# A change to a kernel

A Trainium2 kernel in Tile for eight cores. Each change is traced through the code before it is run; then its result is given, and at the end why.

## The inputs

From the reference program:

~~~python
D_MODEL = 1024
BATCH = 1
SEQ = 512
DEPTH = 1
HEAD_DIM = 64
ATT_Q_HEADS = 8
ATT_KV_HEADS = 2
ATT_GROUP = ATT_Q_HEADS // ATT_KV_HEADS
WINDOW = 128
ROPE_THETA = 10000.0
SGU_HEADS = 8
SGU_CHUNK = 128
ATT_WIDTH = ATT_Q_HEADS * HEAD_DIM
KV_WIDTH = ATT_KV_HEADS * HEAD_DIM
SGU_WIDTH = SGU_HEADS * HEAD_DIM
MIX_WIDTH = ATT_WIDTH + SGU_WIDTH
IN_COLS = ATT_WIDTH + 2 * KV_WIDTH + 2 * SGU_WIDTH
SPLITS = (ATT_WIDTH, ATT_WIDTH + KV_WIDTH, ATT_WIDTH + 2 * KV_WIDTH,
          ATT_WIDTH + 2 * KV_WIDTH + SGU_WIDTH)
PEER_HEADS = 8
PEER_N_KEYS = 128
PEER_N_EXPERTS = PEER_N_KEYS * PEER_N_KEYS
PEER_TOPK = 16
PEER_QDIM = 256
PEER_TOKEN_BLOCK = 128
EPS = 1e-6
kernel_name = "hybrid_sgu_swa_sink_peer_block"
_drawn_inputs = setup_float32
def setup_float32(seed: int = 0) -> dict:
    key = jax.random.key(0)
    ks = jax.random.split(key, 24)
    f32 = jnp.float32
    L, D = DEPTH, D_MODEL
    nrm = lambda k, shape, s: jax.random.normal(k, shape, f32) * s
    gain = lambda k, shape: 1.0 + 0.05 * jax.random.normal(k, shape, f32)
    return {
        "x": jax.random.normal(ks[0], (BATCH, SEQ, D), f32),
        "c": jax.random.normal(ks[1], (BATCH, D), f32),
        "w_ada": nrm(ks[2], (L, D, 6 * D), 0.5 * D ** -0.5),
        "b_ada": nrm(ks[3], (L, 6 * D), 0.02),
        "g_pre_mix": gain(ks[4], (L, D)),
        "g_post_mix": gain(ks[5], (L, D)),
        "g_pre_ffn": gain(ks[6], (L, D)),
        "g_post_ffn": gain(ks[7], (L, D)),
        "w_in": nrm(ks[8], (L, D, IN_COLS), D ** -0.5),
        "w_s": nrm(ks[9], (L, SGU_HEADS, SGU_CHUNK, SGU_CHUNK), SGU_CHUNK ** -0.5),
        "b_s": 1.0 + nrm(ks[10], (L, SGU_HEADS, SGU_CHUNK), 0.02),
        "sgu_ln_g": gain(ks[11], (L, SGU_HEADS, HEAD_DIM)),
        "sgu_ln_b": nrm(ks[12], (L, SGU_HEADS, HEAD_DIM), 0.02),
        "sinks": nrm(ks[13], (L, ATT_Q_HEADS), 0.5),
        "g_att_out": gain(ks[14], (L, ATT_WIDTH)),
        "g_sgu_out": gain(ks[15], (L, SGU_WIDTH)),
        "w_out": nrm(ks[16], (L, MIX_WIDTH, D), MIX_WIDTH ** -0.5),
        "w_query": nrm(ks[17], (L, D, PEER_HEADS * PEER_QDIM), D ** -0.5),
        "sub_keys": nrm(ks[18], (L, PEER_HEADS, 2, PEER_N_KEYS, PEER_QDIM // 2), (PEER_QDIM // 2) ** -0.5),
        "expert_down": nrm(ks[19], (L, PEER_N_EXPERTS, D), D ** -0.5),
        "expert_up": nrm(ks[20], (L, PEER_N_EXPERTS, D), PEER_HEADS ** -0.5),
    }
def setup_float32(seed=0):
    import zlib
    import numpy as np
    out = dict(_drawn_inputs(seed))
    spreads = {}
    factors = {'g_post_ffn': 4.131, 'b_s': 3.058, 'sgu_ln_b': 3.895, 'sinks': 7.413}
    for name, (base, spread) in spreads.items():
        noise = np.random.default_rng([zlib.crc32(name.encode()), seed]).standard_normal(out[name].shape)
        drawn = base * np.exp(spread * noise) if base else spread * noise
        out[name] = __import__('jax').numpy.asarray(drawn.astype(out[name].dtype))
    for name, factor in factors.items():
        out[name] = (out[name] * factor).astype(out[name].dtype)
    return out
def setup_inputs():
    return {k: jnp.asarray(v).astype(jnp.bfloat16) for k, v in setup_float32(0).items()}
~~~

## The kernel

This version passes the check below.

~~~python
import numpy as np
from contextlib import ExitStack
import concourse.bass as bass
from concourse import mybir
from concourse.kernels.custom_comms.mesh import tile_mesh_allgather_device, tile_mesh_alltoall_device
BF = mybir.dt.bfloat16
F32 = mybir.dt.float32
F16 = mybir.dt.float16
U32 = mybir.dt.uint32
ALU = mybir.AluOpType
AF = mybir.ActivationFunctionType
AX = mybir.AxisListType
ET = mybir.EngineType
GRP = [list(range(8))]
EPS = 1e-6
def input_shard_spec():
    e = ("core_a", "core_b", "hbm")
    return {
        "w_ada": (None, e, None),
        "c": (None, e),
        "w_s": (None, e, None, None),
        "b_s": (None, e, None),
        "sgu_ln_g": (None, e, None),
        "sgu_ln_b": (None, e, None),
        "sinks": (None, e),
        "expert_down": (None, e, None),
        "expert_up": (None, e, None),
    }
def _const_f32():
    inv = 10000.0 ** (-np.arange(32, dtype=np.float32) / 32)
    ang = np.arange(512, dtype=np.float32)[:, None] * inv[None, :].astype(np.float32)
    cs = np.stack([np.cos(ang), np.sin(ang)], 1).astype(np.float32)
    return cs.reshape(4, 128, 2, 32).transpose(1, 2, 0, 3).reshape(128, 256)
def _const_bf():
    ident = np.eye(128, dtype=np.float32)
    iota = np.broadcast_to(np.arange(128, dtype=np.float32), (128, 128))
    q = np.arange(128)[:, None]
    k = np.arange(256)[None, :] - 128
    diff = q - k
    valid = (diff >= 0) & (diff < 128)
    m1 = np.where(valid, 0.0, -1e30)
    m0 = np.where(valid & (k >= 0), 0.0, -1e30)
    triu = (np.arange(128)[:, None] <= np.arange(128)[None, :]).astype(np.float32)
    bones = np.zeros((128, 128), np.float32)
    bones[:64, :64] = 1.0 / 512
    bones[64:, 64:] = 1.0 / 512
    ones = np.full((128, 128), 1.0 / 1024, np.float32)
    sel = np.zeros((128, 16), np.float32)
    sel[np.arange(128), np.arange(128) % 16] = 1.0
    return np.concatenate([ident, iota, triu, bones, ones, sel, m0, m1, m1], axis=1)
def kernel(tc, ins, outs):
    with tc.manual_schedule(engines={ET.PE, ET.Activation, ET.DVE, ET.SP}):
        _body(tc, ins, outs)
def _body(tc, ins, outs):
    import ml_dtypes
    nc = tc.nc
    V, S, P, T = nc.vector, nc.scalar, nc.gpsimd, nc.tensor
    SP = nc.sync
    cf_d = nc.inline_tensor(_const_f32(), name="cf_tab")
    cb_d = nc.inline_tensor(_const_bf().astype(ml_dtypes.bfloat16), name="cb_tab")
    e1d = nc.dram_tensor("e1d", [8, 64, 128], F32)
    NM2 = 10
    NW4 = 24
    with ExitStack() as ctx:
        cp = ctx.enter_context(tc.sbuf_pool(name="cp", bufs=1))
        wp = ctx.enter_context(tc.sbuf_pool(name="wp", bufs=1))
        pt = ctx.enter_context(tc.psum_pool(name="pt", bufs=2))
        pb = ctx.enter_context(tc.psum_pool(name="pb", bufs=2))
        mctx = ExitStack()
        pm = mctx.enter_context(tc.psum_pool(name="pm", bufs=1))
        def w4(shape, dt, name):
            return wp.tile(shape, dt, name=name, tag="w4", bufs=NW4)
        def m2(shape, dt, name):
            return wp.tile(shape, dt, name=name, tag="m2", bufs=NM2)
        def m1_(shape, dt, name):
            return wp.tile(shape, dt, name=name, tag="m1", bufs=7)
        def bank(shape, dt=F32, name="bk"):
            return pb.tile(shape, dt, name=name, tag="b")
        def tbank(shape, dt=F32, name="tk"):
            return pt.tile(shape, dt, name=name, tag="t")
        gtile = cp.tile([1, 16], F32, name="gtile")
        gate_n = [0]
        def gate(src):
            j = gate_n[0]
            gate_n[0] += 1
            SP.dma_start(out=gtile[0:1, j:j + 1], in_=src)
        pid = SP.partition_id()
        vpid = V.partition_id()
        NCB = 128 * 5 + 16 + 768
        rows = cp.tile([96, 128], BF, name="rows")
        cb = cp.tile([128, NCB], BF, name="cb")
        cf = cp.tile([128, 256], F32, name="cf")
        wadv = ins["w_ada"][0]
        P.dma_start(out=cb[:, 0:656], in_=cb_d[:, 0:656])
        P.dma_start(out=rows[0:48, :], in_=ins["b_ada"][0].rearrange("(r c) -> r c", c=128))
        cpt = cp.tile([128, 1], BF, name="cpt")
        S.dma_start(out=cpt[:], in_=ins["c"][0].unsqueeze(1))
        wada1 = w4([128, 2048], BF, "wada1")
        S.dma_start(out=wada1[:], in_=wadv[:, 0:2048])
        xall = wp.tile([128, 4, 1024], BF, name="xall", tag="xall", bufs=1)
        for hf in range(2):
            S.dma_start(out=xall[:, 2 * hf:2 * hf + 2], in_=ins["x"][0].rearrange("(b p) d -> p b d", p=128)[:, 2 * hf:2 * hf + 2])
        xt = [xall[:, b] for b in range(4)]
        win = wp.tile([128, 8, 320], BF, name="win")
        wv = ins["w_in"][0].rearrange("(k p) c -> p k c", p=128)
        def ld_win(j, b):
            off = (pid // 4) * 64 + b if j in (1, 2) else pid * 64 + b
            SP.dma_start(out=win[:, :, j * 64:(j + 1) * 64], in_=wv[:, :, bass.ds(off, 64)])
        for i, nm in enumerate(("g_pre_mix", "g_post_mix", "g_pre_ffn", "g_post_ffn")):
            P.dma_start(out=rows[48 + 8 * i:56 + 8 * i, :], in_=ins[nm][0].rearrange("(r c) -> r c", c=128))
        P.dma_start(out=rows[80:88, 0:64], in_=ins["g_att_out"][0].rearrange("(r c) -> r c", c=64))
        P.dma_start(out=rows[80:88, 64:128], in_=ins["g_sgu_out"][0].rearrange("(r c) -> r c", c=64))
        identb = cb[:, 0:128]
        iota = cb[:, 128:256]
        triu = cb[:, 256:384]
        bones = cb[:, 384:512]
        onesb = cb[:, 512:640]
        sel16 = cb[:, 640:656]
        masks = [cb[:, 656:1168], cb[:, 912:1424]]
        epst = cp.tile([128, 1], F32, name="epst")
        mh = cp.tile([128, 4], F32, name="mh")
        dm = cp.tile([128, 2], F32, name="dm")
        V.memset(epst[:], EPS)
        V.memset(mh[:], -0.5)
        V.memset(dm[:, 0:1], 1.0)
        kT = wp.tile([64, 5, 128], F16, name="kT")
        V.memset(kT[:, 0, :], 0.0)
        def preload(func):
            S.activation(dm[:, 1:2], dm[:, 0:1], func)
        wz = cp.tile([128, 512], BF, name="wz")
        V.memset(wz[:], 0.0)
        def warm(n, where=None):
            t = (where or bank)([128, 512], name="warm")
            for _ in range(n):
                T.matmul(t[:], lhsT=wz[:, 0:128], rhs=wz[:], start=True, stop=True)
        ce = cp.tile([128, 1], F32, name="ce")
        ca = cp.tile([128, 1], F32, name="ca")
        cc = cp.tile([128, 2], F16, name="cc")
        preload(AF.Exp)
        S.activation(ce[:], cpt[:], AF.Exp, scale=-1.0)
        preload(AF.Gelu)
        V.tensor_scalar(ce[:], ce[:], 1.0, None, op0=ALU.add)
        V.reciprocal(ce[:], ce[:])
        V.tensor_tensor(out=ca[:], in0=ce[:], in1=cpt[:], op=ALU.mult)
        V.tensor_copy(cc[:, 0:1], ca[:])
        V.tensor_tensor(out=cc[:, 1:2], in0=ca[:], in1=cc[:, 0:1], op=ALU.subtract)
        def ada(w, n, nm):
            pm_ = tbank([128, n, 2], name="pmod" + nm)
            for f in range(n):
                T.matmul(pm_[:, f, :], lhsT=w[f // 16][:, f % 16 * 128:(f % 16 + 1) * 128], rhs=cc[:], start=True, stop=True)
            mine = cp.tile([128, n], F32, name="mymod" + nm)
            V.tensor_reduce(mine[:], pm_[:], axis=AX.X, op=ALU.add)
            allm = cp.tile([128, 8, n], F32, name="modg" + nm)
            tile_mesh_allgather_device(tc, allm[:], mine[:], "R P F -> S P R F", replica_groups=GRP, stream="ada" + nm)
            return allm, mine
        modg1, mine1 = ada([wada1], 16, "1")
        warm(7)
        gate(mine1[0:1, 0:1])
        for j, b in ((0, 0), (1, 512), (2, 640), (3, 768), (4, 1280)):
            ld_win(j, b)
        SP.dma_start(out=cf[:], in_=cf_d[:])
        SP.dma_start(out=cb[:, 656:1424], in_=cb_d[:, 656:1424])
        wsn = cp.tile([128, 128], BF, name="wsn")
        SP.dma_start(out=wsn[:], in_=ins["w_s"][0, 0])
        bs_b = cp.tile([128, 1], BF, name="bs_b")
        SP.dma_start(out=bs_b[:], in_=ins["b_s"][0, 0].unsqueeze(1))
        lng = cp.tile([128, 64], BF, name="lng")
        lnb = cp.tile([128, 64], BF, name="lnb")
        snk_b = cp.tile([128, 1], BF, name="snk_b")
        SP.dma_start(out=lng[:], in_=ins["sgu_ln_g"][0].to_broadcast([128, 64]))
        SP.dma_start(out=lnb[:], in_=ins["sgu_ln_b"][0].to_broadcast([128, 64]))
        SP.dma_start(out=snk_b[:], in_=ins["sinks"][:, :].to_broadcast([128, 1]))
        edv = ins["expert_down"][0].rearrange("(i j) d -> j i d", j=128)
        ed_st = {}
        def ld_ed(i2):
            ed_st[i2] = w4([128, 2, 1024], BF, f"ed{i2}")
            for a in range(2):
                SP.dma_start(out=ed_st[i2][:, a, :], in_=edv[:, 2 * i2 + a, :])
        edT = {}
        fillq = list(range(16))
        def fill(n, eng, where=None):
            for _ in range(n):
                i = fillq.pop(0)
                if i % 2 == 0:
                    edT[i // 2] = w4([128, 2, 8, 128], BF, f"edT{i // 2}")
                p8 = (where or (tbank if i % 2 else bank))([128, 8, 128], BF, name=f"pe{i}")
                for k in range(8):
                    T.transpose(p8[:, k, :], ed_st[i // 2][:, i % 2, k * 128:(k + 1) * 128], identb)
                d = edT[i // 2][:, i % 2]
                if eng == "V":
                    V.tensor_copy(d, p8[:])
                elif eng == "S":
                    S.copy(d, p8[:])
                else:
                    late.append((d, p8))
        late = []
        def evac():
            for d, p8 in late:
                S.copy(d, p8[:])
            late.clear()
        def xbank(shape, dt=F32, name="xk"):
            return pm.tile(shape, dt, name=name, tag="fx", bufs=2)
        wada2 = []
        for q in range(2):
            t = w4([128, 2048], BF, f"wada2{q}")
            SP.dma_start(out=t[:], in_=wadv[:, 2048 + q * 2048:4096 + q * 2048])
            wada2.append(t)
        ld_ed(0)
        ld_ed(1)
        ld_ed(2)
        ld_ed(3)
        wo = []
        def ld_wo(h2_):
            t = w4([128, 2, 1024], BF, f"wo{h2_}")
            for a in range(2):
                SP.dma_start(out=t[a * 64:(a + 1) * 64, :, :],
                             in_=ins["w_out"][0][a * 512 + h2_ * 128:a * 512 + h2_ * 128 + 128, :].rearrange("(h p) d -> p h d", p=64))
            wo.append(t)
        ld_wo(0)
        ld_wo(1)
        xT = []
        for half in range(2):
            xT.append(w4([128, 4, 512], BF, f"xT{half}"))
        ss = cp.tile([128, 4], F32, name="ss")
        identf = cp.tile([128, 128], F32, name="identf")
        identh = cp.tile([128, 128], F16, name="identh")
        ii = cp.tile([128, 64], F32, name="ii")
        junk = m2([128, 1024], BF, "junk")
        vT = cp.tile([128, 88], F32, name="vT")
        def rowsT():
            ps = tbank([128, 88], BF, name="pv")
            T.transpose(ps[:], rows[0:88, :], identb[0:88, 0:88])
            V.tensor_copy(vT[:], ps[:])
        def xblock(b):
            S.activation(junk[:], xt[b], AF.Square, accum_out=ss[:, b:b + 1])
            p8 = tbank([128, 8, 128], BF, name=f"px{b}")
            for k in range(8):
                T.transpose(p8[:, k, :], xt[b][:, k * 128:(k + 1) * 128], identb)
            for hf in range(2):
                (S.copy if b == 3 else V.tensor_copy)(xT[hf][:, :, b * 128:(b + 1) * 128], p8[:, hf * 4:hf * 4 + 4, :])
        xblock(0)
        xblock(1)
        rowsT()
        warm(3)
        gpm, gqm, gpf, gqf, gout = (vT[:, 48 + 8 * i:56 + 8 * i] for i in range(5))
        mod1 = cp.tile([128, 16], F32, name="mod1")
        V.tensor_reduce(mod1[:], modg1[:].rearrange("p r f -> p f r"), axis=AX.X, op=ALU.add)
        V.tensor_tensor(out=mod1[:], in0=mod1[:], in1=vT[:, 0:16], op=ALU.add)
        sh1, sc1 = mod1[:, 0:8], mod1[:, 8:16]
        a1 = cp.tile([128, 8], F32, name="a1")
        V.scalar_tensor_tensor(a1[:], sc1, 1.0, gpm, op0=ALU.add, op1=ALU.mult)
        shh = cp.tile([128, 8, 2], F16, name="shh")
        V.tensor_copy(shh[:], sh1.unsqueeze(2).to_broadcast([128, 8, 2]))
        xblock(2)
        xblock(3)
        msq = cp.tile([128, 4], F32, name="msq")
        r = cp.tile([128, 4], F32, name="r")
        V.tensor_scalar(msq[:], ss[:], 1.0 / 1024, EPS, op0=ALU.mult, op1=ALU.add)
        P.tensor_tensor(out=r[:], in0=msq[:], in1=mh[:], op=ALU.pow)
        ctr = cp.tile([128, 4, 32], F32, name="ctr")
        strr = cp.tile([128, 4, 32], F32, name="strr")
        P.tensor_tensor(out=ctr[:], in0=cf[:, 0:128].rearrange("p (b f) -> p b f", b=4), in1=r[:].unsqueeze(2).to_broadcast([128, 4, 32]), op=ALU.mult)
        P.tensor_tensor(out=strr[:], in0=cf[:, 128:256].rearrange("p (b f) -> p b f", b=4), in1=r[:].unsqueeze(2).to_broadcast([128, 4, 32]), op=ALU.mult)
        wd = wp.tile([128, 8, 320], F16, name="wd")
        for k in range(8):
            if k in (2, 5):
                S.activation(wd[:, k, :], win[:, k, :], AF.Copy, scale=a1[:, k:k + 1])
            else:
                V.tensor_scalar(wd[:, k, :], win[:, k, :], a1[:, k:k + 1], None, op0=ALU.mult)
        rin = cp.tile([128, 4], F32, name="rin")
        rin2 = cp.tile([128, 4, 2], F16, name="rin2")
        V.tensor_tensor(out=rin[:], in0=msq[:], in1=r[:], op=ALU.mult)
        V.tensor_copy(identh[:], identb)
        V.tensor_copy(rin2[:, :, 0], rin[:])
        V.tensor_tensor(out=rin2[:, :, 1], in0=rin[:], in1=rin2[:, :, 0], op=ALU.subtract)
        V.tensor_copy(identf[:], identb)
        V.tensor_tensor(out=ii[:], in0=identb[:, 0:64], in1=identb[:, 64:128], op=ALU.add)
        bs = cp.tile([128, 1], F32, name="bs")
        V.tensor_copy(bs[:], bs_b[:])
        ppq = xbank([128, 4, 128], name="ppq")
        ppv = pm.tile([128, 2, 512], F32, name="ppv")
        def pv_(b):
            return ppv[:, b // 2, b % 2 * 192:b % 2 * 192 + 192]
        warm(2)
        pbias = bank([2, 320], name="pbias")
        for k in range(8):
            T.matmul(pbias[:], lhsT=shh[:, k, :], rhs=win[:, k, :], start=(k == 0), stop=(k == 7))
        bias2 = cp.tile([2, 320], F16, name="bias2")
        S.copy(bias2[:], pbias[:])
        prr = bank([2, 4, 128], F16, name="prr")
        rrow = cp.tile([2, 4, 128], F16, name="rrow")
        for k in range(8):
            for b in range(4):
                T.matmul(ppq[:, b, :], lhsT=xT[k // 4][:, k % 4, b * 128:(b + 1) * 128], rhs=wd[:, k, 0:128], start=(k == 0 and b == 0), stop=False)
            if k == 5:
                for b in range(4):
                    T.transpose(prr[:, b, :], rin2[:, b, :], identh[:])
                V.tensor_copy(rrow[:], prr[:])
        for b in range(4):
            T.matmul(ppq[:, b, :], lhsT=rrow[:, b, :], rhs=bias2[:, 0:128], start=False, stop=(b == 3))
        p1 = xbank([128, 128], BF, name="pws")
        T.transpose(p1[:], wsn[:], identb)
        psc = []
        for pr in range(2):
            t = bank([128, 2, 256], name=f"psc{pr}")
            psc.append(t)
            T.matmul(t[:].rearrange("p a k -> p (a k)"), lhsT=identb, rhs=masks[pr], start=True, stop=False)
        t1 = m2([128, 4, 4, 32], F32, "t1")
        t2 = m2([128, 4, 4, 32], F32, "t2")
        qk16 = m1_([128, 4, 128], F16, "qk16")
        def cw_(t, n):
            return t[:].unsqueeze(2).to_broadcast([128, 4, n, 32])
        pq4 = ppq[:].rearrange("p b (g f) -> p b g f", f=32)
        t1a = t1[:].rearrange("p b (h a) f -> p b h a f", h=2)
        t2a = t2[:].rearrange("p b (h a) f -> p b h a f", h=2)
        qka = qk16[:].rearrange("p b (h a f) -> p b h a f", h=2, a=2)
        V.tensor_tensor(out=t1[:], in0=pq4, in1=cw_(ctr, 4), op=ALU.mult)
        V.tensor_tensor(out=t2[:], in0=pq4, in1=cw_(strr, 4), op=ALU.mult)
        V.tensor_tensor(out=qka[:, :, :, 0, :], in0=t1a[:, :, :, 0, :], in1=t2a[:, :, :, 1, :], op=ALU.subtract)
        V.tensor_tensor(out=qka[:, :, :, 1, :], in0=t1a[:, :, :, 1, :], in1=t2a[:, :, :, 0, :], op=ALU.add)
        uv = m2([128, 4, 128], F32, "uv")
        v16 = m1_([128, 4, 64], F16, "v16")
        for k in range(5):
            for b in range(4):
                T.matmul(pv_(b), lhsT=xT[k // 4][:, k % 4, b * 128:(b + 1) * 128], rhs=wd[:, k, 128:320], start=(k == 0 and b % 2 == 0), stop=False)
        pqk = [tbank([64, 4, 128], F16, name=f"pqk{a}") for a in range(2)]
        for a in range(2):
            for b in range(4):
                T.transpose(pqk[a][:, b, :], qk16[:, b, a * 64:(a + 1) * 64], identh[:])
        qT = m1_([64, 4, 128], F16, "qT")
        S.activation(qT[:], pqk[0][:], AF.Copy, scale=0.125)
        V.tensor_copy(kT[:, 1:5, :], pqk[1][:])
        wsT = cp.tile([128, 128], BF, name="wsT")
        V.tensor_tensor(out=wsT[:], in0=p1[:], in1=triu, op=ALU.mult)
        for k in range(5, 8):
            for b in range(4):
                T.matmul(pv_(b), lhsT=xT[k // 4][:, k % 4, b * 128:(b + 1) * 128], rhs=wd[:, k, 128:320], start=(k == 0 and b % 2 == 0), stop=False)
        for b in range(4):
            T.matmul(pv_(b), lhsT=rrow[:, b, :], rhs=bias2[:, 128:320], start=False, stop=(b % 2 == 1))
        for b in range(4):
            S.activation(uv[:, b, :], pv_(b)[:, 64:192], AF.Gelu, scale=r[:, b:b + 1])
        preload(AF.Exp)
        snk = cp.tile([128, 1], F32, name="snk")
        V.tensor_copy(snk[:], snk_b[:])
        p16 = m2([128, 4, 256], F16, "p16")
        den = cp.tile([128, 4], F32, name="den")
        negm = cp.tile([128, 4], F32, name="negm")
        mx = cp.tile([128, 4], F32, name="mx")
        for pr in range(2):
            for a in range(2):
                b = pr * 2 + a
                T.matmul(psc[pr][:, a, :], lhsT=qT[:, b, :], rhs=kT[:, b:b + 2, :].rearrange("p a b -> p (a b)"), start=False, stop=(a == 1))
        for pr in range(2):
            if pr:
                mv = cp.tile([128, 4, 2], F32, name="mv")
                bst = cp.tile([128, 4, 6], F32, name="bst")
                for b in range(4):
                    V.bn_stats(bst[:, b, :], uv[:, b, 64:128])
                for b in range(4):
                    V.bn_aggr(mv[:, b, :], bst[:, b, :])
                rs = cp.tile([128, 4], F32, name="rs")
                V.tensor_scalar(rs[:], mv[:, :, 1], EPS, None, op0=ALU.add)
                P.tensor_tensor(out=rs[:], in0=rs[:], in1=mh[:], op=ALU.pow)
                modg2, mine2 = ada(wada2, 32, "2")
                gate(mine2[0:1, 0:1])
                for h2_ in range(2, 4):
                    ld_wo(h2_)
            V.tensor_reduce(mx[:, 2 * pr:2 * pr + 2], psc[pr][:], axis=AX.X, op=ALU.max)
            V.tensor_scalar(negm[:, 2 * pr:2 * pr + 2], mx[:, 2 * pr:2 * pr + 2], snk[:], -1.0, op0=ALU.max, op1=ALU.mult)
            for a in range(2):
                b = pr * 2 + a
                S.activation(p16[:, b, :], psc[pr][:, a, :], AF.Exp, bias=negm[:, b:b + 1], accum_out=den[:, b:b + 1])
        V.tensor_tensor(out=v16[:].rearrange("p (g b) c -> p g b c", g=2), in0=ppv[:, :, 0:384].rearrange("p g (b c) -> p g b c", b=2)[:, :, :, 0:64],
                        in1=r[:].rearrange("p (g b) -> p g b", g=2).unsqueeze(3).to_broadcast([128, 2, 2, 64]), op=ALU.mult)
        sk_e = cp.tile([128, 4], F32, name="sk_e")
        S.activation(sk_e[:], negm[:], AF.Exp, bias=snk[:])
        fill(2, "late", xbank)
        vn = m1_([128, 4, 64], F32, "vn")
        vn16 = m1_([128, 4, 64], F16, "vn16")
        rden = cp.tile([128, 4], F32, name="rden")
        ppt = [bank([128, 4, 128], F16, name=f"ppt{a}") for a in range(2)]
        for b in range(4):
            for a in range(2):
                if b == 0 and a == 0:
                    continue
                T.transpose(ppt[b // 2][:, b % 2 * 2 + a, :], p16[:, b, a * 128:(a + 1) * 128], identh[:])
        pT = m2([128, 8, 128], F16, "pT")
        V.tensor_copy(pT[:, 1:4, :], ppt[0][:, 1:4, :])
        S.copy(pT[:, 4:8, :], ppt[1][:])
        evac()
        for E, bb in ((V, (0, 1)), (P, (2, 3))):
            h_ = slice(bb[0], bb[1] + 1)
            for b in bb:
                E.tensor_scalar(vn[:, b, :], uv[:, b, 64:128], mv[:, b, 0:1], rs[:, b:b + 1], op0=ALU.subtract, op1=ALU.mult)
            E.tensor_tensor(out=vn[:, h_], in0=vn[:, h_], in1=lng[:].unsqueeze(1).to_broadcast([128, 2, 64]), op=ALU.mult)
            E.tensor_tensor(out=vn16[:, h_], in0=vn[:, h_], in1=lnb[:].unsqueeze(1).to_broadcast([128, 2, 64]), op=ALU.add)
        V.tensor_tensor(out=rden[:], in0=den[:], in1=sk_e[:], op=ALU.add)
        V.reciprocal(rden[:], rden[:])
        patt = bank([128, 4, 64], name="patt")
        for b in range(4):
            T.matmul(patt[:, b, :], lhsT=pT[:, 2 * b + 1, :], rhs=v16[:, b, :], start=True, stop=(b == 0))
            if b:
                T.matmul(patt[:, b, :], lhsT=pT[:, 2 * b, :], rhs=v16[:, b - 1, :], start=False, stop=True)
        pmx = tbank([128, 4, 64], name="pmx")
        T.matmul(pmx[:].rearrange("p a b -> p (a b)"), lhsT=wsT[:], rhs=vn16[:].rearrange("p a b -> p (a b)"), start=True, stop=True)
        as_ = m2([128, 4, 128], F32, "as_")
        V.scalar_tensor_tensor(as_[:, :, 64:128], pmx[:], bs[:], uv[:, :, 0:64], op0=ALU.add, op1=ALU.mult)
        V.tensor_tensor(out=as_[:, :, 0:64], in0=patt[:], in1=rden[:].unsqueeze(2).to_broadcast([128, 4, 64]), op=ALU.mult)
        ysend = m2([128, 8, 64], F32, "ysend")
        for hf in range(2):
            pas = bank([128, 2, 128], name=f"pas{hf}")
            for b in range(2):
                T.transpose(pas[:, b, :], as_[:, 2 * hf + b, :], identf[:])
            (V.tensor_copy if hf else S.copy)(ysend[:].rearrange("p s (b t) -> p s b t", b=4)[:, :, 2 * hf:2 * hf + 2], pas[:].rearrange("p b (s t) -> p s b t", s=8))
        preload(AF.Sqrt)
        yT = m2([128, 8, 64], F32, "yT")
        tile_mesh_alltoall_device(tc, yT[:], ysend[:], replica_groups=GRP, stream="mix")
        mctx.close()
        pc = ctx.enter_context(tc.psum_pool(name="pc", bufs=4))
        def cbank(shape, dt=F32, name="bk"):
            return pc.tile(shape, dt, name=name, tag="c")
        gate(ysend[0:1, 0, 0:1])
        wq = []
        wqv = ins["w_query"][0].rearrange("(k p) c -> p k c", p=128)
        def ld_wq(k):
            t = w4([128, 2048], BF, f"wq{k}")
            for a in range(2):
                SP.dma_start(out=t[:, a * 1024:(a + 1) * 1024], in_=wqv[:, k, a * 1024:(a + 1) * 1024])
            wq.append(t)
        ld_ed(4)
        ld_ed(5)
        for k in range(8):
            ld_wq(k)
        def vp(out, in0, in1, op):
            for E, k in ((V, slice(0, 6)), (P, slice(6, 8))):
                E.tensor_tensor(out=out[:, k], in0=in0[:, k], in1=in1[:, k], op=op)
        def bc(v, w=64):
            return v.unsqueeze(2).to_broadcast([128, 8, w])
        def norm_sq(src, name, w=64):
            sq = wp.tile([128, 8, w], BF, name="sq" + name, tag="sq", bufs=2)
            S.activation(sq[:], src, AF.Square)
            return sq
        def norm_sum(sq, ones_l, name, w=64):
            pss = tbank([128, w], name="pss" + name)
            for k in range(8):
                T.matmul(pss[:], lhsT=ones_l, rhs=sq[:, k, :], start=(k == 0), stop=(k == 7))
            rt = cp.tile([128, w], F32, name="rt" + name)
            S.activation(rt[:], pss[:], AF.Sqrt, bias=epst[:])
            V.reciprocal(rt[:], rt[:])
            return rt[:].unsqueeze(1).to_broadcast([128, 8, w])
        warm(1, cbank)
        fill(2, "V")
        sq = norm_sq(yT[:], "y")
        yg = m2([128, 8, 64], F32, "yg")
        vp(yg, yT, bc(gout), ALU.mult)
        rr = norm_sum(sq, bones, "y")
        yh = m1_([128, 8, 64], F16, "yh")
        vp(yh, yg, rr, ALU.mult)
        mod2 = cp.tile([128, 32], F32, name="mod2")
        V.tensor_reduce(mod2[:], modg2[:].rearrange("p r f -> p f r"), axis=AX.X, op=ALU.add)
        V.tensor_tensor(out=mod2[:], in0=mod2[:], in1=vT[:, 16:48], op=ALU.add)
        gt1, sh2, sc2, gt2 = (mod2[:, 8 * i:8 * i + 8] for i in range(4))
        a2 = cp.tile([128, 8], F32, name="a2")
        V.scalar_tensor_tensor(a2[:], sc2, 1.0, gpf, op0=ALU.add, op1=ALU.mult)
        gg1 = cp.tile([128, 8], F32, name="gg1")
        V.tensor_tensor(out=gg1[:], in0=gt1, in1=gqm, op=ALU.mult)
        gg2 = cp.tile([128, 8], F32, name="gg2")
        V.tensor_tensor(out=gg2[:], in0=gt2, in1=gqf, op=ALU.mult)
        xoT = cp.tile([128, 8, 64], F32, name="xoT")
        for half in range(2):
            V.tensor_copy(xoT[:, half * 4:half * 4 + 4, :].rearrange("p k (b t) -> p k b t", b=4),
                          xT[half][:].rearrange("p k (b q) -> p k b q", b=4)[:, :, :, bass.ds(vpid * 16, 16)])
        fill(2, "S", cbank)
        fill(1, "late", cbank)
        pw = []
        sq = wp.tile([128, 8, 64], BF, name="sqw", tag="sq", bufs=2)
        y1 = m2([128, 8, 64], F32, "y1")
        for g in range(2):
            pw.append(cbank([128, 4, 64], name=f"pw{g}"))
            for d4 in range(4):
                dc = g * 4 + d4
                for h in range(8):
                    T.matmul(pw[g][:, d4, :], lhsT=wo[h // 2][:, h % 2, dc * 128:(dc + 1) * 128], rhs=yh[:, h, :], start=(h == 0), stop=(h == 7))
            S.activation(sq[:, g * 4:g * 4 + 4], pw[g][:], AF.Square)
        for g in range(2):
            V.tensor_tensor(out=y1[:, g * 4:g * 4 + 4], in0=pw[g][:], in1=gg1[:, g * 4:g * 4 + 4].unsqueeze(2).to_broadcast([128, 4, 64]), op=ALU.mult)
        rr = norm_sum(sq, onesb, "w")
        evac()
        fill(1, "S", cbank)
        warm(5)
        vp(y1, y1, rr, ALU.mult)
        x1 = m2([128, 8, 64], F32, "x1")
        vp(x1, y1, xoT, ALU.add)
        sq = norm_sq(x1[:], "x")
        h2 = m2([128, 8, 64], F32, "h2")
        vp(h2, x1, bc(a2[:]), ALU.mult)
        rr = norm_sum(sq, onesb, "x")
        fill(2, "S", cbank)
        fill(2, "S", tbank)
        warm(1)
        vp(h2, h2, rr, ALU.mult)
        h2h = m1_([128, 8, 64], F16, "h2h")
        h2l = m1_([128, 8, 64], F16, "h2l")
        vp(h2h, h2, bc(sh2), ALU.add)
        h2a = wp.tile([128, 8, 512], F16, name="h2a", tag="xall", bufs=1)
        tile_mesh_allgather_device(tc, h2a[:], h2h[:].rearrange("p a b -> p (a b)"), "R P F -> S P R F", replica_groups=GRP, stream="h2")
        V.tensor_tensor(out=h2[:], in0=h2[:], in1=bc(sh2), op=ALU.add)
        V.tensor_tensor(out=h2l[:], in0=h2[:], in1=h2h[:], op=ALU.subtract)
        preload(AF.Gelu)
        gate(h2h[0:1, 0, 0:2].bitcast(F32))
        sk = w4([128, 16, 128], BF, "sk")
        SP.dma_start(out=sk[:], in_=ins["sub_keys"][0].rearrange("h p n d -> (h p n) d").rearrange("(q r) d -> q r d", r=16))
        ld_ed(6)
        ld_ed(7)
        pq = [bank([128, 8, 64], name=f"pq{g}") for g in range(2)]
        def qk_(k, part):
            for hp in range(16):
                T.matmul(pq[hp // 8][:, hp % 8, :], lhsT=wq[k][:, hp * 128:(hp + 1) * 128], rhs=part[:, k, :],
                         start=(k == 0 and part is h2h and hp % 8 == 0), stop=(k == 7 and part is h2l and hp % 8 == 7))
        AT = wp.tile([128, 16, 512], BF, name="AT")
        def expA(i):
            pa = cbank([128, 512], name=f"pa{i}")
            for k in range(8):
                T.matmul(pa[:].rearrange("p (r t) -> p r t", r=8), lhsT=edT[i // 2][:, i % 2, k, :], rhs=h2a[:, :, k * 64:(k + 1) * 64], start=(k == 0), stop=(k == 7))
            S.activation(AT[:, i, :], pa[:], AF.Gelu)
        for ks in ((0, 1, 2, 3), (4, 5), (6, 7)):
            for part in (h2h, h2l):
                for k in ks:
                    qk_(k, part)
        expA(0)
        skT = wp.tile([128, 16, 128], BF, name="skT")
        for g in range(2):
            p8 = tbank([128, 8, 128], BF, name=f"psk{g}")
            for k in range(8):
                T.transpose(p8[:, k, :], sk[:, g * 8 + k, :], identb)
            S.copy(skT[:].rearrange("p h (a r) -> p r (h a)", r=16)[:, g * 8:(g + 1) * 8, :], p8[:])
        qh = m2([128, 16, 64], F16, "qh")
        ql = m2([128, 16, 64], F16, "ql")
        sS = wp.tile([128, 4, 2, 128], F32, name="sS")
        for g in range(2):
            V.tensor_copy(qh[:, g * 8:(g + 1) * 8, :], pq[g][:])
            V.tensor_tensor(out=ql[:, g * 8:(g + 1) * 8, :], in0=pq[g][:], in1=qh[:, g * 8:(g + 1) * 8, :], op=ALU.subtract)
        expA(1)
        for g in range(2):
            pS = tbank([128, 2, 2, 128], name=f"pS{g}")
            for tl in range(2):
                for hh in range(2):
                    h = 2 * (2 * g + tl) + hh
                    for p in range(2):
                        T.matmul(pS[hh * 64:(hh + 1) * 64, tl, p, :], lhsT=qh[:, 2 * h + p, :], rhs=skT[:, 2 * h + p, :], start=True, stop=False)
                        T.matmul(pS[hh * 64:(hh + 1) * 64, tl, p, :], lhsT=ql[:, 2 * h + p, :], rhs=skT[:, 2 * h + p, :], start=False, stop=True)
            V.tensor_copy(sS[:, 2 * g:2 * g + 2], pS[:])
        eu = []
        euv = ins["expert_up"][0].rearrange("(i j) d -> j i d", j=128)
        def ld_eu(i2):
            t = w4([128, 2, 1024], BF, f"eu{i2}")
            SP.dma_start(out=t[:], in_=euv[:, 2 * i2:2 * i2 + 2, :])
            eu.append(t)
        m0 = cp.tile([128, 4, 16], F32, name="m0")
        m1 = cp.tile([128, 4, 16], F32, name="m1")
        ix = cp.tile([128, 4, 16], U32, name="ix")
        nm1 = cp.tile([128, 4], F32, name="nm1")
        s2 = m2([128, 4, 128], F32, "s2")
        e1s = m2([128, 4, 128], F32, "e1s")
        for tl in range(4):
            V.max(m1[:, tl, 0:8], sS[:, tl, 1, :])
        V.tensor_scalar(nm1[:], m1[:, :, 0], -1.0, None, op0=ALU.mult)
        for tl in range(4):
            S.activation(e1s[:, tl, :], sS[:, tl, 1, :], AF.Exp, bias=nm1[:, tl:tl + 1])
        ld_eu(0)
        ld_eu(1)
        for hh in range(2):
            SP.dma_start(out=e1d[hh * 4:hh * 4 + 4].rearrange("l t n -> t l n"), in_=e1s[hh * 64:hh * 64 + 64])
        e1b = {}
        def ld_e1b(c):
            for u in range(2):
                e1b[c, u] = wp.tile([128, 8, 128], F32, name=f"e1b{c}{u}", tag="e1b", bufs=4)
                SP.dma_start(out=e1b[c, u][:], in_=e1d[:, c * 16 + u * 8:c * 16 + u * 8 + 8, :].rearrange("a t n -> a (t n)").unsqueeze(1).to_broadcast([8, 16, 1024]))
        ld_e1b(0)
        ld_e1b(1)
        for i2 in range(2, 8):
            ld_eu(i2)
        for tl in range(4):
            V.match_replace(s2[:, tl, :], m1[:, tl, 0:8], sS[:, tl, 1, :], -1e30)
            V.max(m1[:, tl, 8:16], s2[:, tl, :])
        for i in range(2, 7):
            expA(i)
        for tl in range(4):
            V.max(m0[:, tl, 0:8], sS[:, tl, 0, :])
        for tl in range(4):
            V.match_replace(s2[:, tl, :], m0[:, tl, 0:8], sS[:, tl, 0, :], -1e30)
        for tl in range(4):
            V.max(m0[:, tl, 8:16], s2[:, tl, :])
        for tl in range(4):
            V.max_index(ix[:, tl, 0:8], m0[:, tl, 0:8], sS[:, tl, 0, :])
        for tl in range(4):
            V.max_index(ix[:, tl, 8:16], m0[:, tl, 8:16], s2[:, tl, :])
        m0s = cp.tile([128, 4, 16], F32, name="m0s")
        m1s = cp.tile([128, 4, 16], F32, name="m1s")
        V.tensor_tensor(out=m0s[:], in0=m0[:], in1=m0[:, :, 0:1].to_broadcast([128, 4, 16]), op=ALU.subtract)
        V.tensor_tensor(out=m1s[:], in0=m1[:], in1=m1[:, :, 0:1].to_broadcast([128, 4, 16]), op=ALU.subtract)
        cand = cp.tile([128, 4, 54], F32, name="cand")
        off = 0
        for a, b, n in ((0, 1, 16), (1, 2, 8), (2, 4, 5), (4, 8, 3), (8, 16, 1)):
            sz = (b - a) * n
            V.tensor_tensor(out=cand[:, :, off:off + sz].rearrange("p t (a n) -> p t a n", n=n),
                            in0=m0s[:, :, a:b].unsqueeze(3).to_broadcast([128, 4, b - a, n]),
                            in1=m1s[:, :, 0:n].unsqueeze(2).to_broadcast([128, 4, b - a, n]), op=ALU.add)
            off += sz
        ctop = cp.tile([128, 4, 24], F32, name="ctop")
        cw = cp.tile([128, 4, 54], F32, name="cw")
        for tl in range(4):
            V.max(ctop[:, tl, 0:8], cand[:, tl, :])
        for tl in range(4):
            V.match_replace(cw[:, tl, :], ctop[:, tl, 0:8], cand[:, tl, :], -1e30)
        for tl in range(4):
            V.max(ctop[:, tl, 8:16], cw[:, tl, :])
        for tl in range(4):
            V.match_replace(cw[:, tl, :], ctop[:, tl, 8:16], cw[:, tl, :], -1e30)
        for tl in range(4):
            V.max(ctop[:, tl, 16:24], cw[:, tl, :])
        q3 = cp.tile([128, 3, 4, 16], F32, name="q3")
        pre = cp.tile([128, 3, 4, 16], F32, name="pre")
        mid = cp.tile([128, 4], F32, name="mid")
        V.tensor_tensor(out=mid[:], in0=ctop[:, :, 15], in1=ctop[:, :, 16], op=ALU.add)
        V.tensor_copy(pre[:, 1], ctop[:, :, 0:16])
        V.scalar_tensor_tensor(pre[:, 0], mid[:].unsqueeze(2).to_broadcast([128, 4, 16]), 0.5, m0s[:], op0=ALU.mult, op1=ALU.subtract)
        V.tensor_copy(pre[:, 2], m0s[:])
        V.scalar_tensor_tensor(pre[:, 0], m1s[:, :, 15:16].to_broadcast([128, 4, 16]), 1.0 + 1e-5, pre[:, 0], op0=ALU.mult, op1=ALU.max)
        V.tensor_copy(q3[:, 2], ix[:])
        ex = cp.tile([128, 3, 4, 16], F32, name="ex")
        S.activation(ex[:], pre[:], AF.Exp)
        preload(AF.Gelu)
        zz = cp.tile([128, 4], F32, name="zz")
        V.tensor_reduce(zz[:], ex[:, 1], axis=AX.X, op=ALU.add)
        V.tensor_copy(q3[:, 0], ex[:, 0])
        V.reciprocal(zz[:], zz[:])
        V.tensor_tensor(out=q3[:, 1], in0=ex[:, 2], in1=zz[:].unsqueeze(2).to_broadcast([128, 4, 16]), op=ALU.mult)
        for i in range(7, 9):
            expA(i)
        ptk = tbank([128, 3, 64], name="ptk")
        for a in range(3):
            for hh in range(2):
                q = slice(hh * 64, hh * 64 + 64)
                T.matmul(ptk[q, a, :], lhsT=q3[q, a].rearrange("p t k -> p (t k)"), rhs=ii[q, :], start=True, stop=True)
        tk = cp.tile([128, 3, 64], F32, name="tkT")
        V.tensor_copy(tk[:], ptk[:])
        fill(len(fillq), "S")
        Rt, oht, grt = {}, {}, {}
        def gate_ops(c):
            Rt[c] = w4([128, 16, 128], BF, f"R{c}")
            oht[c] = w4([128, 16, 128], BF, f"oh{c}")
            for t in range(16):
                tt = c * 16 + t
                V.scalar_tensor_tensor(Rt[c][:, t, :], e1b[c, t // 8][:, t % 8, :], tk[:, 0, tt:tt + 1], e1b[c, t // 8][:, t % 8, :], op0=ALU.is_ge, op1=ALU.mult)
                (P if t % 2 else V).tensor_scalar(oht[c][:, t, :], iota, tk[:, 2, tt:tt + 1], tk[:, 1, tt:tt + 1], op0=ALU.is_equal, op1=ALU.mult)
        gst = {}
        def gate_mm(c, q4):
            if q4 == 0:
                gst[c] = w4([128, 8, 16, 16], BF, f"gs{c}")
            gs = gst[c]
            pg = bank([128, 4, 128], name=f"pg{c}{q4}")
            for t in range(4):
                T.matmul(pg[:, t, :], lhsT=Rt[c][:, q4 * 4 + t, :], rhs=oht[c][:, q4 * 4 + t, :], start=True, stop=True)
            S.copy(gs[:].rearrange("p s i t -> p (s i) t")[:, :, q4 * 4:q4 * 4 + 4], pg[:].rearrange("p t i -> p i t"))
            if q4 == 3:
                grt[c] = w4([128, 8, 16, 16], BF, f"gr{c}")
                tile_mesh_alltoall_device(tc, grt[c][:].rearrange("p s i t -> p s (i t)"), gs[:].rearrange("p s i t -> p s (i t)"), replica_groups=GRP, stream=f"g{c % 2}")
        gat, yrt, y2t, obt, rrt, sqt, pzt, oat = {}, {}, {}, {}, {}, {}, {}, {}
        def ga_op(c):
            gat[c] = w4([128, 16, 8, 16], BF, f"ga{c}")
            for u in range(2 if c == 0 else 1):
                v = slice(u * 8, u * 8 + 8) if c == 0 else slice(0, 16)
                V.tensor_tensor(out=gat[c][:, v], in0=grt[c][:].rearrange("p r i t -> p i r t")[:, v],
                                in1=AT[:].rearrange("p i (r t) -> p i r t", r=8)[:, v, :, c * 16:(c + 1) * 16], op=ALU.mult)
        def experts(c, hooks):
            cuts = (0, 512, 1024) if c < 3 else (0, 512, 768, 1024)
            py = [cbank([128, cuts[q + 1] - cuts[q]], name=f"py{c}{q}") for q in range(len(cuts) - 1)]
            yb = m2([128, 1024], BF, f"yb{c}")
            yrt[c] = m2([128, 1024], BF, f"yr{c}")
            def mm_(i, hf):
                T.matmul(py[hf][:], lhsT=gat[c][:, i].rearrange("p r t -> p (r t)"), rhs=eu[i // 2][:, i % 2, cuts[hf]:cuts[hf + 1]],
                         start=(i == 0), stop=(i == 15))
            if c < 3:
                for i in range(16):
                    mm_(i, 0)
                    mm_(i, 1)
                    if i in hooks:
                        hooks[i]()
                S.copy(yb[:, 0:512], py[0][:])
                S.copy(yb[:, 512:1024], py[1][:])
                tile_mesh_alltoall_device(tc, yrt[c][:], yb[:], "R (S t) d -> S (R t) d", replica_groups=GRP, stream=f"y{c % 2}")
            else:
                for q in range(3):
                    h_ = slice(cuts[q], cuts[q + 1])
                    for i in range(16):
                        mm_(i, q)
                        if i == 15:
                            S.copy(yb[:, h_], py[q][:])
                            tile_mesh_alltoall_device(tc, yrt[c][:, h_], yb[:, h_], "R (S t) d -> S (R t) d", replica_groups=GRP, stream=f"y{(1, 0, 2)[q]}")
                        if (q, i) in hooks:
                            hooks[q, i]()
        def fin1(c):
            pz = tbank([128, 8, 16], name=f"pz{c}")
            pzt[c] = pz
            for dc in range(8):
                T.matmul(pz[:, dc, :], lhsT=yrt[c][:, dc * 128:(dc + 1) * 128], rhs=sel16, start=True, stop=True)
            sqt[c] = norm_sq(pz[:], f"f{c}", 16)
            y2t[c] = wp.tile([128, 8, 16], F32, name=f"y2{c}", tag="y2", bufs=2)
            V.tensor_tensor(out=y2t[c][:], in0=pz[:], in1=bc(gg2[:], 16), op=ALU.mult)
        def fin2(c):
            rr = norm_sum(sqt[c], onesb, f"f{c}", 16)
            V.tensor_tensor(out=y2t[c][:], in0=y2t[c][:], in1=rr, op=ALU.mult)
            ob = wp.tile([128, 2, 16, 4], BF, name=f"ob{c}", tag="ob", bufs=2)
            V.tensor_tensor(out=ob[:].rearrange("p u t k -> p k u t"), in0=y2t[c][:].rearrange("p (k u) t -> p k u t", u=2),
                            in1=x1[:, :, c * 16:(c + 1) * 16].rearrange("p (k u) t -> p k u t", u=2), op=ALU.add)
            obt[c] = ob
        def send(c, obr):
            oat[c] = w4([64, 8, 256], BF, f"oa{c}")
            tile_mesh_allgather_device(tc, oat[c][:], obr[:].rearrange("p u e -> p (u e)"), "R P F -> S P R F", replica_groups=GRP, stream=f"o{c % 2}")
            SP.dma_start(out=outs[0][0, c * 128:(c + 1) * 128, :].rearrange("(r t) (k e) -> (t k) r e", r=8, e=256), in_=oat[c][:])
        def fin3(c):
            po = tbank([64, 2, 128], BF, name=f"po{c}")
            for u in range(2):
                T.transpose(po[:, u, :], obt[c][:, u].rearrange("p t k -> p (t k)"), identb)
            obr = wp.tile([64, 2, 128], BF, name=f"obr{c}", tag="sq", bufs=2)
            V.tensor_copy(obr[:], po[:])
            send(c, obr)
        x1r = []
        def x1rows():
            t = m1_([128, 2, 16, 4], F32, "x1p")
            P.tensor_copy(t[:].rearrange("p u t k -> p k u t"), x1[:, :, 48:64].rearrange("p (k u) t -> p k u t", u=2))
            px = tbank([64, 2, 128], name="px1")
            for u in range(2):
                T.transpose(px[:, u, :], t[:, u].rearrange("p t k -> p (t k)"), identf[:])
            x1r.append(m1_([64, 2, 128], F32, "x1r"))
            S.copy(x1r[0][:], px[:])
        last = {}
        def fin_part(q):
            if q == 0:
                last["pz"] = tbank([128, 8, 16], name="pz3")
                last["sq"] = wp.tile([128, 8, 16, 4], BF, name="sqf3", tag="sq", bufs=2)
                last["u"] = wp.tile([128, 2, 16, 4], F32, name="y23", tag="y2", bufs=2)
            pz, sq, u_ = last["pz"], last["sq"], last["u"]
            ks = slice((0, 4, 6)[q], (4, 6, 8)[q])
            n = ks.stop - ks.start
            for dc in range(ks.start, ks.stop):
                T.matmul(pz[:, dc, :], lhsT=yrt[3][:, dc * 128:(dc + 1) * 128], rhs=sel16, start=True, stop=True)
            S.activation(sq[:, ks], pz[:, ks].unsqueeze(3).to_broadcast([128, n, 16, 4]), AF.Square)
            V.tensor_tensor(out=u_[:, :, :, ks.start // 2:ks.stop // 2].rearrange("p u t k -> p k u t"), in0=pz[:, ks].rearrange("p (k u) t -> p k u t", u=2),
                            in1=gg2[:, ks].rearrange("p (k u) -> p k u", u=2).unsqueeze(3).to_broadcast([128, n // 2, 2, 16]), op=ALU.mult)
        def fin_last():
            fin_part(2)
            sq, u_ = last["sq"], last["u"]
            pss = bank([64, 1], name="pssf3")
            for k in range(8):
                T.matmul(pss[:], lhsT=sq[:, k].rearrange("p t k -> p (t k)"), rhs=onesb[:, 0:1], start=(k == 0), stop=(k == 7))
            pu = cbank([64, 2, 128], name="pu")
            for u in range(2):
                T.transpose(pu[:, u, :], u_[:, u].rearrange("p t k -> p (t k)"), identf[:])
            rt = cp.tile([64, 1], F32, name="rtf3")
            S.activation(rt[:], pss[:], AF.Sqrt, bias=epst[0:64])
            V.reciprocal(rt[:], rt[:])
            obr = wp.tile([64, 2, 128], BF, name="obr3", tag="sq", bufs=2)
            V.scalar_tensor_tensor(obr[:], pu[:], rt[:, 0:1], x1r[0][:], op0=ALU.mult, op1=ALU.add)
            oa = w4([64, 8, 256], BF, "oa3")
            for g in range(2):
                h_ = slice(g * 32, g * 32 + 32)
                tile_mesh_allgather_device(tc, oa[h_], obr[h_].rearrange("p u e -> p (u e)"), "R P F -> S P R F", replica_groups=GRP, stream=f"o{1 + g}")
            for g in range(2):
                h_ = slice(g * 32, g * 32 + 32)
                (S if g else SP).dma_start(out=outs[0][0, 384:512, :].rearrange("(r t) (k e) -> (t k) r e", r=8, e=256)[h_], in_=oa[h_])
        def mm(c):
            return {2 * q + 1: (lambda q=q: gate_mm(c, q)) for q in range(4)}
        def fins(**k):
            return {int(i[1:]): (lambda f=f: f[0](f[1])) for i, f in k.items()}
        gate_ops(0)
        for i in range(9, 12):
            expA(i)
        gate_mm(0, 0)
        gate_mm(0, 1)
        expA(12)
        gate_mm(0, 2)
        gate_mm(0, 3)
        gate_ops(1)
        ld_e1b(2)
        for i in range(13, 16):
            expA(i)
        ga_op(0)
        gate_ops(2)
        ld_e1b(3)
        experts(0, {**mm(1), **{9 + 2 * q: (lambda q=q: gate_mm(2, q)) for q in range(4)}})
        preload(AF.Sqrt)
        ga_op(1)
        gate_ops(3)
        ga_op(2)
        experts(1, {8: lambda: fin1(0), 9: lambda: gate_mm(3, 0), 10: lambda: fin2(0), 11: lambda: gate_mm(3, 1),
                    12: lambda: gate_mm(3, 2), 13: lambda: fin3(0), 14: lambda: gate_mm(3, 3)})
        experts(2, {2: lambda: ga_op(3), 4: lambda: x1rows(), 8: lambda: fin1(1), 10: lambda: fin2(1), 13: lambda: fin3(1)})
        experts(3, {(1, 1): lambda: fin1(2), (1, 5): lambda: fin2(2), (1, 11): lambda: fin_part(0), (2, 1): lambda: fin3(2), (2, 13): lambda: fin_part(1)})
        fin_last()
~~~

## The check

Each version is built for the chip and then run in the instruction-level simulator with its race detector on. The run must end, and the outputs must be finite and agree with the reference within bounds. A version can fail by a data race, a semaphore race, a deadlock, NaN or inf, wrong values, a read of memory that it has not written, or a refusal by the build. The simulator fills memory that was never written with NaN and refuses most reads of bytes that still belong to an earlier tile. Tile gives a tile its slot at its first write; tiles of one tag take their slots in the order in which the code first writes them, while other ready work may be reordered; a deadlock over slots is found when the kernel is built.

## Change 1, to the kernel above

~~~diff
--- before.py
+++ after.py
@@ -298,13 +298,6 @@
                 V.tensor_copy(rrow[:], prr[:])
         for b in range(4):
             T.matmul(ppq[:, b, :], lhsT=rrow[:, b, :], rhs=bias2[:, 0:128], start=False, stop=(b == 3))
-        p1 = xbank([128, 128], BF, name="pws")
-        T.transpose(p1[:], wsn[:], identb)
-        psc = []
-        for pr in range(2):
-            t = bank([128, 2, 256], name=f"psc{pr}")
-            psc.append(t)
-            T.matmul(t[:].rearrange("p a k -> p (a k)"), lhsT=identb, rhs=masks[pr], start=True, stop=False)
         t1 = m2([128, 4, 4, 32], F32, "t1")
         t2 = m2([128, 4, 4, 32], F32, "t2")
         qk16 = m1_([128, 4, 128], F16, "qk16")
@@ -320,7 +313,7 @@
         V.tensor_tensor(out=qka[:, :, :, 1, :], in0=t1a[:, :, :, 1, :], in1=t2a[:, :, :, 0, :], op=ALU.add)
         uv = m2([128, 4, 128], F32, "uv")
         v16 = m1_([128, 4, 64], F16, "v16")
-        for k in range(5):
+        for k in range(6):
             for b in range(4):
                 T.matmul(pv_(b), lhsT=xT[k // 4][:, k % 4, b * 128:(b + 1) * 128], rhs=wd[:, k, 128:320], start=(k == 0 and b % 2 == 0), stop=False)
         pqk = [tbank([64, 4, 128], F16, name=f"pqk{a}") for a in range(2)]
@@ -330,9 +323,7 @@
         qT = m1_([64, 4, 128], F16, "qT")
         S.activation(qT[:], pqk[0][:], AF.Copy, scale=0.125)
         V.tensor_copy(kT[:, 1:5, :], pqk[1][:])
-        wsT = cp.tile([128, 128], BF, name="wsT")
-        V.tensor_tensor(out=wsT[:], in0=p1[:], in1=triu, op=ALU.mult)
-        for k in range(5, 8):
+        for k in range(6, 8):
             for b in range(4):
                 T.matmul(pv_(b), lhsT=xT[k // 4][:, k % 4, b * 128:(b + 1) * 128], rhs=wd[:, k, 128:320], start=(k == 0 and b % 2 == 0), stop=False)
         for b in range(4):
@@ -340,6 +331,11 @@
         for b in range(4):
             S.activation(uv[:, b, :], pv_(b)[:, 64:192], AF.Gelu, scale=r[:, b:b + 1])
         preload(AF.Exp)
+        psc = []
+        for pr in range(2):
+            t = bank([128, 2, 256], name=f"psc{pr}")
+            psc.append(t)
+            T.matmul(t[:].rearrange("p a k -> p (a k)"), lhsT=identb, rhs=masks[pr], start=True, stop=False)
         snk = cp.tile([128, 1], F32, name="snk")
         V.tensor_copy(snk[:], snk_b[:])
         p16 = m2([128, 4, 256], F16, "p16")
@@ -370,6 +366,10 @@
             for a in range(2):
                 b = pr * 2 + a
                 S.activation(p16[:, b, :], psc[pr][:, a, :], AF.Exp, bias=negm[:, b:b + 1], accum_out=den[:, b:b + 1])
+        p1 = tbank([128, 128], BF, name="pws")
+        T.transpose(p1[:], wsn[:], identb)
+        wsT = cp.tile([128, 128], BF, name="wsT")
+        V.tensor_tensor(out=wsT[:], in0=p1[:], in1=triu, op=ALU.mult)
         V.tensor_tensor(out=v16[:].rearrange("p (g b) c -> p g b c", g=2), in0=ppv[:, :, 0:384].rearrange("p g (b c) -> p g b c", b=2)[:, :, :, 0:64],
                         in1=r[:].rearrange("p (g b) -> p g b", g=2).unsqueeze(3).to_broadcast([128, 2, 2, 64]), op=ALU.mult)
         sk_e = cp.tile([128, 4], F32, name="sk_e")
@@ -388,12 +388,13 @@
         V.tensor_copy(pT[:, 1:4, :], ppt[0][:, 1:4, :])
         S.copy(pT[:, 4:8, :], ppt[1][:])
         evac()
-        for E, bb in ((V, (0, 1)), (P, (2, 3))):
-            h_ = slice(bb[0], bb[1] + 1)
+        for E, bb in ((V, (0, 1, 2)), (P, (3,))):
+            h_ = slice(bb[0], bb[-1] + 1)
+            n = len(bb)
             for b in bb:
                 E.tensor_scalar(vn[:, b, :], uv[:, b, 64:128], mv[:, b, 0:1], rs[:, b:b + 1], op0=ALU.subtract, op1=ALU.mult)
-            E.tensor_tensor(out=vn[:, h_], in0=vn[:, h_], in1=lng[:].unsqueeze(1).to_broadcast([128, 2, 64]), op=ALU.mult)
-            E.tensor_tensor(out=vn16[:, h_], in0=vn[:, h_], in1=lnb[:].unsqueeze(1).to_broadcast([128, 2, 64]), op=ALU.add)
+            E.tensor_tensor(out=vn[:, h_], in0=vn[:, h_], in1=lng[:].unsqueeze(1).to_broadcast([128, n, 64]), op=ALU.mult)
+            E.tensor_tensor(out=vn16[:, h_], in0=vn[:, h_], in1=lnb[:].unsqueeze(1).to_broadcast([128, n, 64]), op=ALU.add)
         V.tensor_tensor(out=rden[:], in0=den[:], in1=sk_e[:], op=ALU.add)
         V.reciprocal(rden[:], rden[:])
         patt = bank([128, 4, 64], name="patt")
@@ -404,8 +405,10 @@
         pmx = tbank([128, 4, 64], name="pmx")
         T.matmul(pmx[:].rearrange("p a b -> p (a b)"), lhsT=wsT[:], rhs=vn16[:].rearrange("p a b -> p (a b)"), start=True, stop=True)
         as_ = m2([128, 4, 128], F32, "as_")
-        V.scalar_tensor_tensor(as_[:, :, 64:128], pmx[:], bs[:], uv[:, :, 0:64], op0=ALU.add, op1=ALU.mult)
-        V.tensor_tensor(out=as_[:, :, 0:64], in0=patt[:], in1=rden[:].unsqueeze(2).to_broadcast([128, 4, 64]), op=ALU.mult)
+        for hf in range(2):
+            h_ = slice(2 * hf, 2 * hf + 2)
+            V.tensor_tensor(out=as_[:, h_, 0:64], in0=patt[:, h_], in1=rden[:, h_].unsqueeze(2).to_broadcast([128, 2, 64]), op=ALU.mult)
+            V.scalar_tensor_tensor(as_[:, h_, 64:128], pmx[:, h_], bs[:], uv[:, h_, 0:64], op0=ALU.add, op1=ALU.mult)
         ysend = m2([128, 8, 64], F32, "ysend")
         for hf in range(2):
             pas = bank([128, 2, 128], name=f"pas{hf}")
~~~

### Trace

1. Hunks, in order.
   - (a) Removes the early `pws` transpose (tag `fx`) and the early `psc` loop (tag `b`).
   - (b) The first `ppv` loop goes from `range(5)` to `range(6)`.
   - (c) Removes the `wsT` product; the second loop becomes `range(6, 8)`.
   - (d) Puts the `psc` loop after `preload(AF.Exp)`.
   - (e) Puts `pws` (now `tbank`, tag `t`) and `wsT` after the softmax loop.
   - (f) The LayerNorm split becomes blocks 0-2 on V and block 3 on P, with a width `n`.
   - (g) The `as_` products are cut into two halves and their order is swapped.

2. Does the contraction into `ppv` still cover every k once? The first loop runs k=0,1,2,3,4,5 and the second 6,7; then `rrow` by `bias2` ends the group with `stop=(b % 2 == 1)`. At k=0, `start` is true for b=0 (bank 0, columns 0:192) and b=2 (bank 1). For b=1, columns 192:384 find cleared bits and overwrite, as the Trainium skill's PSUM page describes for a matmul without `first_mm`. At k=5 the operands are `xT[1][:, 1, ...]` and `wd[:, 5, 128:320]`. The latter is written by `S.activation(wd[:, k, :], ...)` for k in (2, 5), well before, and `ppq` already reads `wd[:, 5, 0:128]`. At k=7 `start` is false. Eight terms plus bias: the sum is intact.

3. Is the mask still in `psc` before the scores add to it? The mask matmul `lhsT=identb, rhs=masks[pr], start=True` now stands just before `T.matmul(psc[pr][:, a, :], ... start=False, stop=(a == 1))`. PE is manually scheduled, so program order holds, and matmuls start and complete in program order. The mask output is 2 x 256 fp32 = 2048 bytes, the full bank. Its bits are set on all columns, so a=0 and a=1 both accumulate. Nothing else starts a group in those banks in between.

4. Which `b` slots do the `psc` tiles get? The tag's first writes run: warm(2), `pbias`, `prr`, `psc0`, `psc1`, `ppt0`, `ppt1`, `patt`, `pas0`, `pas1`. No `bank` call lies between the old and new places, so the sequence is as before. `psc0` needs `pbias` released (S copy to `bias2`) and `psc1` needs `prr` released (V copy to `rrow`); both stand far earlier on their engines. `ppt0` needs the Exp reads of `psc0`, which stand ahead of any S work that depends on `ppt`. No cycle arises.

5. What does the `fx` tag look like without `pws`? Now `ppq`, `pe0`, `pe1` share two slots: `ppq` slot 0, `pe0` slot 1, `pe1` slot 0. `pe1` waits for the readers of `ppq`, the V products into `t1` and `t2`. Those stand before the qk transposes. Both `pe` tiles stay live until `evac()`, and no further `xbank` tile follows before `mctx.close()`. Two live tiles fit two slots.

6. What of `pws` on tag `t`? The order is `pqk0`, `pqk1`, `pmod2` (inside `ada`), `pws`, `pmx`. With two slots: `pqk0` 0, `pqk1` 1, `pmod2` 0, `pws` 1, `pmx` 0. `pws` waits on `V.tensor_copy(kT[:, 1:5, :], pqk[1][:])`, much earlier on V. `pmx` waits on the `mine` reduction inside `ada`, also earlier. Could V block on `wsT` while PE waits for V? The PE instructions ahead of `T.transpose(p1[:], wsn[:], identb)` are the scores and the 32 ada matmuls, and these need `qT`, `kT`, `wada2` and `cc`, nothing from V after `wsT`. The wait runs one way only.

7. Is the moved `wsT` written before it is read? Its reader is `T.matmul(pmx..., lhsT=wsT[:], ...)`, below the product in hunk (e). Its inputs: `p1`, from the transpose one line above; `triu`, in `cb[:, 0:656]`, loaded at the start. The output of the transpose is bf16, 128 unit-step elements, so the pairs fill aligned words. The product has one PSUM input and an SBUF output, which VectorE may do.

8. Does hunk (f) leave any block of `vn16` unwritten? V: `bb=(0,1,2)`, `h_ = slice(0, 3)`, `n=3`, shapes [128, 3, 64]. P: `bb=(3,)`, `h_ = slice(3, 4)`, `n=1`; `lng[:].unsqueeze(1).to_broadcast([128, 1, 64])` matches `vn[:, 3:4]`. All four blocks are covered once, with disjoint bytes. P touches `uv`, `mv`, `rs`, `vn`, `vn16`, `lng`, `lnb`, all SBUF, so GpSimd's exclusion from PSUM is not met.

9. On P the chain `tensor_scalar`, multiply, add reads what P itself wrote. The GPSIMD page warns about another core's partitions; here each core reads only its own 16 partitions. Tile also tracks the overlap on `vn`. The new name `n` is rebound in `_body`: `fill`, `ada`, `warm` and `cw_` take `n` as a parameter, and `fin_part` assigns its own. No closure reads the outer one.

10. Hunk (g): hf=0 gives `slice(0, 2)`, hf=1 `slice(2, 4)`. `patt[:, h_]` is [128, 2, 64], and `rden[:, h_].unsqueeze(2)` broadcasts to the same. `pmx[:, h_]` and `uv[:, h_, 0:64]` agree, with one PSUM tensor input each. Columns 0:64 and 64:128 of all four blocks are written before `pas0` reads blocks 0-1 and `pas1` blocks 2-3.

11. Can the earlier start of `pas0` collide with V still reading `patt`? Under the alternation of step 4, `ppt0` and `patt` share one slot, `ppt1` and `pas0` the other. PE writes `pas0` in the bank that `S.copy(pT[:, 4:8, :], ppt[1][:])` has drained, while V reads `patt` and `pmx` elsewhere. `pas1` takes `patt`'s bank only after the hf=1 read. The banks differ, so no collision arises.

12. Do activation, SBUF slots or collectives change? `v16`, `vn`, `vn16`, `as_` and `ysend` keep their first-write order; `wsT` and the `cp` tiles have own tags. Streams and gates are untouched, and no table function moves.

13. Weighing: the riskiest new access is `pws` in the two-slot `t` tag between `pmod2` and `pmx`. It is closed by the early `kT` copy that frees `pqk1` and the reduction that frees `pmod2`. Next is the late mask start in `psc`, closed by PE order. No fault was found; the forecast is a pass, with values the same up to which engine forms block 2's normalisation.

Verdict before the run: it passes the check (chance of passing: 93 in 100).

### Result

The version passed the check.

## Why change 1 passed

A near version deadlocked:

~~~text
concourse.bass_interp.DeadlockException: Deadlock detected!
Tile pe1_550 (needed by I-551, InstMatmult from kernel.py::188) is waiting for a slot of tag 'fx' of pool 'pm' (bufs=2); all of that tag's slots are held by pe0_541, pws_535.
If the tiles on a line above must be live at the same time, raise bufs= for their tag or give some of them another tag.
Core 0, ins I-552, InstMatmult from kernel.py::188 deadlocked waiting for instruction I-551, InstMatmult from kernel.py::188 to start in instruction I-552
Core 0, ins I-553, InstMatmult from kernel.py::188 deadlocked waiting for instruction I-551, InstMatmult from kernel.py::188 to start in instruction I-553
[cut]
~~~

From that version to this one:

~~~diff
--- before.py
+++ after.py
@@ -367,6 +367,8 @@
                 b = pr * 2 + a
                 S.activation(p16[:, b, :], psc[pr][:, a, :], AF.Exp, bias=negm[:, b:b + 1], accum_out=den[:, b:b + 1])
-        p1 = xbank([128, 128], BF, name="pws")
+        p1 = tbank([128, 128], BF, name="pws")
         T.transpose(p1[:], wsn[:], identb)
+        wsT = cp.tile([128, 128], BF, name="wsT")
+        V.tensor_tensor(out=wsT[:], in0=p1[:], in1=triu, op=ALU.mult)
         V.tensor_tensor(out=v16[:].rearrange("p (g b) c -> p g b c", g=2), in0=ppv[:, :, 0:384].rearrange("p g (b c) -> p g b c", b=2)[:, :, :, 0:64],
                         in1=r[:].rearrange("p (g b) -> p g b", g=2).unsqueeze(3).to_broadcast([128, 2, 2, 64]), op=ALU.mult)
@@ -394,6 +396,4 @@
             E.tensor_tensor(out=vn[:, h_], in0=vn[:, h_], in1=lng[:].unsqueeze(1).to_broadcast([128, n, 64]), op=ALU.mult)
             E.tensor_tensor(out=vn16[:, h_], in0=vn[:, h_], in1=lnb[:].unsqueeze(1).to_broadcast([128, n, 64]), op=ALU.add)
-        wsT = cp.tile([128, 128], BF, name="wsT")
-        V.tensor_tensor(out=wsT[:], in0=p1[:], in1=triu, op=ALU.mult)
         V.tensor_tensor(out=rden[:], in0=den[:], in1=sk_e[:], op=ALU.add)
         V.reciprocal(rden[:], rden[:])
~~~

The place most easily broken is where the late `pws` takes its PSUM slot and when that slot is freed. In this version `p1 = tbank([128, 128], BF, name="pws")` uses tag `t`, and its only reader, `V.tensor_tensor(out=wsT[:], in0=p1[:], in1=triu, op=ALU.mult)`, follows at once, before `fill(2, "late", xbank)`. Tag `fx` then holds only `ppq`, `pe0` and `pe1`; `pe1` reuses `ppq`'s slot, whose readers stand far earlier.

The near version wrote `p1 = xbank(...)` and kept the `wsT` product below `evac()` and the LayerNorm loop. Its message names `pe1` waiting for tag `fx`, bufs=2, held by `pe0` and `pws`. `pe0` is released by `evac()`, which copies `pe0` and `pe1` together and only after `S.copy(pT[:, 4:8, :], ppt[1][:])`; the `ppt` transposes stand on PE behind `pe1`'s transposes. `pws` is released by a V product standing after `V.tensor_copy(pT[:, 1:4, :], ppt[0][:, 1:4, :])`, which needs those same PE transposes. Neither slot could come free.

The deciding rule is from the message: a tag needs at least as many slots as it has tiles that must be live at the same time. In the starting kernel the `wsT` product stood before `fill`, which protected it.

The trace in hindsight. The forecast was right, by the right cause. Steps 5 and 6 decided it: step 5 counts `ppq`, `pe0`, `pe1` on two `fx` slots with `pe0` and `pe1` live until `evac()`; step 6 shows that `pws` on tag `t` waits only for the `kT` copy and that no PE work ahead of it needs a later V result.



The result settles the doubts over slots in steps 4 to 6, and in the simulator the values after the moved mask matmul and the uneven LayerNorm split. Step 11's statement on banks rests on slot alternation, which the run does not print; on the chip it is not run.

To carry over. When a PSUM tile's first write moves later under manual schedule, list the tiles of its tag live at that point, and check that each one's releasing read does not stand behind work that waits for the slot.
